# A change to a kernel

A Trainium2 kernel in Tile. Each change is traced through the code before it is run; then its result is given, and at the end why.

## The inputs

From the reference program:

~~~python
D_MODEL = 1024
BATCH = 1
SEQ = 1024
DEPTH = 1
PLE_DIM = 256
HEAD_DIM = 64
FOX_HEADS = 8
SB_HEADS = 8
FOX_WIDTH = FOX_HEADS * HEAD_DIM
SB_WIDTH = SB_HEADS * HEAD_DIM
D_FF = 2816
Q_BLOCK = 128
EPS = 1e-6
FORGET_BIAS_INIT = 2.0
IN_SIZES = (FOX_WIDTH, FOX_WIDTH, FOX_WIDTH, FOX_HEADS, SB_WIDTH, SB_WIDTH, SB_WIDTH, D_MODEL, D_MODEL)
IN_WIDTH = 3 * FOX_WIDTH + FOX_HEADS + 3 * SB_WIDTH + 2 * D_MODEL
kernel_name = "hybrid_fox_stickbreak_macaron_ple"
_drawn_inputs = setup_inputs
def setup_inputs(seed: int = 0) -> dict:
    key = jax.random.key(seed)
    ks = jax.random.split(key, 24)
    def w(k, shape, fan_in):
        return jax.random.normal(k, shape, jnp.float32) * (fan_in ** -0.5)
    def gain(k, shape):
        return 1.0 + 0.05 * jax.random.normal(k, shape, jnp.float32)
    L = DEPTH
    return {
        "x": jax.random.normal(ks[0], (BATCH, SEQ, D_MODEL), jnp.float32),
        "p": jax.random.normal(ks[1], (DEPTH, BATCH, SEQ, PLE_DIM), jnp.float32),
        "ffn1_norm": gain(ks[2], (L, D_MODEL)),
        "ffn1_w_gate": w(ks[3], (L, D_MODEL, D_FF), D_MODEL),
        "ffn1_w_up": w(ks[4], (L, D_MODEL, D_FF), D_MODEL),
        "ffn1_w_down": w(ks[5], (L, D_FF, D_MODEL), D_FF),
        "mix_norm": gain(ks[6], (L, D_MODEL)),
        "w_in": w(ks[7], (L, D_MODEL, IN_WIDTH), D_MODEL),
        "forget_bias": FORGET_BIAS_INIT + 0.1 * jax.random.normal(ks[8], (L, FOX_HEADS), jnp.float32),
        "q_norm": gain(ks[9], (L, HEAD_DIM)),
        "k_norm": gain(ks[10], (L, HEAD_DIM)),
        "w_branch_fox": w(ks[11], (L, FOX_WIDTH, D_MODEL), FOX_WIDTH),
        "w_branch_sb": w(ks[12], (L, SB_WIDTH, D_MODEL), SB_WIDTH),
        "w_out": w(ks[13], (L, D_MODEL, D_MODEL), D_MODEL),
        "ffn2_norm": gain(ks[14], (L, D_MODEL)),
        "ffn2_w_gate": w(ks[15], (L, D_MODEL, D_FF), D_MODEL),
        "ffn2_w_up": w(ks[16], (L, D_MODEL, D_FF), D_MODEL),
        "ffn2_w_down": w(ks[17], (L, D_FF, D_MODEL), D_FF),
        "ple_norm": gain(ks[18], (L, D_MODEL)),
        "w_ple_gate": w(ks[19], (L, D_MODEL, D_MODEL), D_MODEL),
        "w_ple_proj": w(ks[20], (L, PLE_DIM, D_MODEL), PLE_DIM),
    }
def setup_inputs(seed=0):
    import zlib
    import numpy as np
    out = dict(_drawn_inputs(seed))
    spreads = {}
    factors = {'ffn1_norm': 2.688,
     'forget_bias': 33.536,
     'q_norm': 7.221,
     'k_norm': 7.121,
     'ffn2_norm': 3.37,
     'ple_norm': 56.208}
    for name, (base, spread) in spreads.items():
        noise = np.random.default_rng([zlib.crc32(name.encode()), seed]).standard_normal(out[name].shape)
        drawn = base * np.exp(spread * noise) if base else spread * noise
        out[name] = __import__('jax').numpy.asarray(drawn.astype(out[name].dtype))
    for name, factor in factors.items():
        out[name] = (out[name] * factor).astype(out[name].dtype)
    return out
~~~

## The kernel

This version passes the check below. Parts that the changes do not touch are left out, as marked.

~~~python
from contextlib import ExitStack
from itertools import chain as seq, islice
import types
import concourse.bass as bass
import concourse.tile as tile
from concourse import mybir
from concourse._compat import with_exitstack
from concourse.masks import make_identity
F32 = mybir.dt.float32
F32R = mybir.dt.float32r
BF16 = mybir.dt.bfloat16
AF = mybir.ActivationFunctionType
# ... lines 13 to 15 left out
P = 128
S = 1024
# ... lines 18 to 22 left out
HD = 64
# ... lines 24 to 26 left out
PSUM = {"sc": 3, "pt": 2, "av": 1, "pf": 2}
BUFS = {"X": 2, "H": 4, "RAW": 2, "WH": 3, "WL": 3, "T": 6, "GF": 2, "RN": 2,
        "Q": 2, "KH": 2, "KL": 2, "Y": 2, "PT": 4}
# ... lines 30 to 37 left out
):
    nc = tc.nc
    cp = ctx.enter_context(tc.tile_pool(name="const", bufs=1))
    st = ctx.enter_context(tc.tile_pool(name="stats", bufs=4))
    sb = ctx.enter_context(tc.tile_pool(name="sb", bufs=2))
    pp = ctx.enter_context(tc.tile_pool(name="pp", bufs=2, space=bass.MemoryType.PSUM))
    dp = ctx.enter_context(tc.tile_pool(name="dram", bufs=1, space=bass.MemoryType.DRAM))
    uid = [0]
    def nm(s):
        uid[0] += 1
        return f"{s}_{uid[0]}"
    def slot(tag, shape, dt=F32):
        pad = -shape[-1] % 16
        t = sb.tile([*shape[:-1], shape[-1] + pad], dt, tag=tag, bufs=BUFS[tag], name=nm(tag))
        return t[:, :, :shape[-1]] if pad else t
    def stat(shape, tag, bufs=4):
        return st.tile(shape, F32, tag=tag, bufs=bufs, name=nm(tag))
    ring = [0, 0, 0]
    def bank(tag):
        return pp.tile([P, 512], F32, tag=tag, bufs=PSUM[tag], name=nm("ps"))
    def ps1():
        ring[0] += 1
        return bank(("pt", "pf", "pt", "pf")[ring[0] % 4])
    def ps2():
        ring[1] += 1
        return bank(("sc", "sc", "sc", "av")[ring[1] % 4])
    last = {}
    manual = [False]
    def pe(ins):
        order("pe", ins)
    def order(key, ins):
        prev = last.get(key)
        if prev is not None and not manual[0]:
            tc.add_manual_dep(ins.ins, prev.ins.name, NOSYNC, reason="order")
        last[key] = ins
    def f(ap):
        return ap.bitcast(F32)
    def run(steps):
        for _ in steps:
            pass
    def weave(steps, side):
        done = 0
        for _ in steps:
            done += 1
            for call in side.pop(done, ()):
                call()
        assert not side
    def split(hi, lo, src, eng_hi, eng_lo, ordered=False):
        a = nc.scalar.copy(hi, src) if eng_hi is nc.scalar else eng_hi.tensor_copy(hi, src)
        b = eng_lo.tensor_sub(lo, src, f(hi))
        if ordered:
            order("act" if eng_hi is nc.scalar else "dve", a)
            order("dve", b)
# ... lines 91 to 100 left out
    def wsplit(raw, nk, n, tags=("WH", "WL"), eng_lo=nc.gpsimd):
        hi = whigh(raw, nk, n, tags[0])
        return hi, wlow(raw, hi, nk, n, tags[1], eng_lo)
    def whigh(raw, nk, n, tag):
        hi = slot(tag, [P, nk, n], F32R)
        order("wh", nc.scalar.copy(hi[:], raw[:]))
        return hi
    def wlow(raw, hi, nk, n, tag, eng_lo=nc.gpsimd):
        lo = slot(tag, [P, nk, n], F32R)
        if nk == 1:
            parts = [(slice(None), slice(None), slice(i * n // 2, (i + 1) * n // 2)) for i in range(2)]
        else:
            parts = [(slice(None), slice(i * nk // 2, (i + 1) * nk // 2)) for i in range(2)]
        for part in parts:
            ins = eng_lo.tensor_sub(lo[part], raw[part], f(hi[part]))
            if eng_lo is nc.gpsimd:
                order("wl", ins)
# ... lines 118 to 135 left out
    yd = dp.tile([8, 2, P, S], F32, name="y_pairs")
# ... lines 137 to 139 left out
    def scratch():
        return {"t": [slot("PT", [P, 2, 512]) for _ in range(2)], "n": 0}
    def norm_begin(X, i, half, q, tags=("Q", "Q", "KH", "KH")):
        return {"x": X, "g": gains[:, i, :], "half": half, "q": q, "tags": tags, "w": {}}
    def norm_sq(N, k, eng=nc.gpsimd):
# ... lines 145 to 153 left out
        add = lambda eng: eng.tensor_add(N["acc"], N["acc"], d)
        if eng is None:
            return lambda: add(nc.vector)
        add(eng)
    def norm_sum(N, ps):
        acc = N.pop("acc")
# ... lines 160 to 166 left out
    def norm_row(N, ps):
        rs = N.pop("r")
# ... lines 169 to 180 left out
    def norm_high(N, k):
        if "B" not in N:
            N["B"] = [slot("H", [P, 2, 4, 512], F32R) for _ in range(2)]
        nc.scalar.copy(N["B"][k // 4][:, 0, k % 4, :], N["x"][:, k, :])
# ... lines 185 to 189 left out
    def spread(gB):
        ones = slot("T", [1, P])
        nc.vector.memset(ones[:], 1.0)
        banks = [bank("sc") for _ in range(2)]
# ... lines 194 to 198 left out
    def busy(n):
        if not zero:
            zero.append(slot("T", [P, 512], BF16))
            nc.vector.memset(zero[0][:], 0.0)
            return
        ps = bank("av")
        for _ in range(n):
            pe(nc.tensor.matmul(ps[:], zero[0][:, 0:P], zero[0][:], start=True, stop=True))
    def rows_stat(N, t, tag, first=False):
# ... lines 208 to 214 left out
        else:
            nc.gpsimd.tensor_scalar(ss[:], ss[:], EPS, None, ALU.add)
        nc.gpsimd.tensor_tensor(rs[:], ss[:], mhalf[:, 0:1], ALU.pow)
    def rows_mul(N, t):
        nc.vector.scalar_tensor_tensor(N["h"][t][:], N["x"][:, t, :], N["r"].pop(t)[:], N["g"][:], ALU.mult, ALU.mult)
# ... lines 220 to 224 left out
    def rows_high(N, t, new_bank):
        cs = slice(t * P, (t + 1) * P)
        N["v"] = N.get("v", {})
        N["v"][t] = [turn(N["h"][t], b, new_bank()) for b in range(2)]
        for b in range(2):
            nc.scalar.copy(N["B"][b][:, 0, :, cs], N["v"][t][b])
    def rows_low(N, t):
        cs = slice(t * P, (t + 1) * P)
        for b, v in enumerate(N["v"].pop(t)):
            nc.vector.tensor_sub(N["B"][b][:, 1, :, cs], v, f(N["B"][b][:, 0, :, cs]))
# ... lines 235 to 272 left out
    def up_step(N, X, dst, F, i, t):
# ... lines 274 to 282 left out
        elif i == 5:
            if t == 0:
                norm_sum(N[0], bank("pt"))
            elif t == 2:
                norm_row(N[0], bank("pf"))
# ... lines 288 to 291 left out
        elif i == 6:
            finished(X, dst, 1, t)
            if t == 0:
                norm_mul(N[0], 7)
                N[0]["q"]["t"].append(slot("Y", [P, 2, 512]))
# ... lines 297 to 299 left out
            N[0]["adds"].append(norm_sq(N[1], t, None))
            for k in ((0, 1, 2), (3, 4), (5, 6), (7,))[t]:
                norm_low(N[0], k)
            if t == 3:
                for add in N[0].pop("adds"):
                    add()
    def up_first(N, F):
# ... lines 307 to 310 left out
        norm_sum(N[1], bank("sc"))
# ... lines 312 to 317 left out
        norm_row(N[1], bank("av"))
# ... lines 319 to 335 left out
    UP_TAGS = {"raw": {0: ("GF", "RN"), 1: ("WH", "WH"), 2: ("RAW", "RAW"), 3: ("WH", "WH"), 4: ("KH", "KL")}, "sum": {1: "WH", 2: "KL", 3: "KL"}, "hl": ("WL", "WL", "WL", "KL") + ("PT",) * 4 + ("WL", "WL", "WL", "PT"), "B": HOMES}
# ... lines 337 to 346 left out
    def make_down(wdown, hid, chunks, scale, sum_tags):
# ... lines 348 to 354 left out
        def wd_block(c, k, dh, tags):
            out = []
            for (j0, j1), tag in zip(pairs(c), tags):
                t = slot(tag, [P, 2, 512])[:, 0:j1 - j0, :]
                nc.sync.dma_start(t, wdown[k][:, j0:j1, dh * 512:dh * 512 + 512])
                out.append(t)
# ... lines 361 to 375 left out
        def load_hid(c, i, held=None):
            raw = A_[c, i] = []
            tags = (("GF", "RN"), ("KH", "KL"), ("Q", "Q"))[(7 * c + i) % 3]
            for (j0, j1), tag in zip(pairs(c), tags):
                if held is not None and j1 == chunks[c][1]:
# ... lines 381 to 383 left out
                raw.append(t)
            if held is not None:
                raw.append(held)
# ... lines 387 to 393 left out
        def prep(c, i):
            wt = D_[c, *((0, 0), (1, 0), ("t2",), ("t1",), (1, 1), (0, 1), (1, 0))[i]]
            for which, src in ((1, wt), (0, A_.pop((c, i), ()))):
# ... lines 397 to 406 left out
        def product(c, i, X):
            g = 0 if i in (0, 2, 5, 6) else 1
            fresh = i in (0, 1, 3)
            if fresh:
                groups[g] = [bank(t) for t in (("sc", "sc", "sc", "av"), ("pt", "pf", "pt", "pf"))[g]]
            act, wt = OP.pop((c, i))
# ... lines 413 to 420 left out
            def evict(t):
# ... lines 422 to 424 left out
                else:
                    nc.vector.scalar_tensor_tensor(xs, groups[g][t][:], scale, xs, ALU.mult, ALU.add)
# ... lines 427 to 439 left out
    def make_up(N, src, nm_, tags, first_fn, first_done=None, over=None):
# ... lines 441 to 447 left out
        def part(n, m):
            r = W[n]["r"]
            one, two = slice(0, P), slice(P, 256)
# ... lines 451 to 453 left out
        def plain(f_, half, parts=(0, 1), out=True):
            if parts[0] == 0:
                bank_of["plain", f_] = bank(("pt", "pf")[f_])
            ps = bank_of["plain", f_]
            i = 12 * parts[0]
            for kh in parts:
# ... lines 460 to 466 left out
        def silu(f_, half):
            if 0 not in E:
                E[0] = [slot(t, [P, 2, 512]) for t in ("GF", "RN")]
            nc.scalar.activation(E[0][f_][:, half, :], bank_of.pop(("plain", f_))[:], first_fn)
# ... lines 471 to 483 left out
        def prep(n, m, eng=nc.vector):
# ... lines 485 to 488 left out
            tag = tags["hl"][k] if k < len(tags["hl"]) else tags.get("cycle", ("WL", "WL", "WL", "Q", "Q", "PT"))[k % 6]
# ... lines 490 to 499 left out
        def product(n, m, cols=slice(0, 512)):
            key = (n, {1: "b", 6: "b", 7: "b", 4: "b", 2: "a", 5: "d", 3: "d"}[m])
            if m in (1, 2, 5):
                bank_of[key] = bank({"b": "sc", "a": "pt", "d": "pf"}[key[1]])
# ... lines 504 to 527 left out
        def pieces(m, a, j):
            t = B[m]
            if not isinstance(t, list):
                return [(slice(0, 4), cut(t, a, j))]
            if rows():
                return [(slice(2 * i, 2 * i + 2), t[2 * a + i][:, :, j * P:(j + 1) * P]) for i in range(2)]
            return [(slice(0, 1), t[2 * a + j // 2][:, j % 2:j % 2 + 1, :])]
        def high(m, j, src):
            for ks, hi in pieces(m, 0, j):
                nc.scalar.copy(hi, src[:, ks] if len(src.shape) == 3 and src.shape[1] > 1 else src)
        def low(m, j, src, eng=nc.vector):
            for (ks, hi), (_, lo) in zip(pieces(m, 0, j), pieces(m, 1, j)):
                eng.tensor_sub(lo, src[:, ks] if src.shape[1] > 1 else src, f(hi))
# ... lines 541 to 554 left out
        def combo_a(j):
# ... lines 556 to 559 left out
            if rows():
                C["w", j] = slot(tags["w"][j], [P, 2, 4, P])
                for i in range(2):
                    C["turn"] = C.get("turn", 0) + 1
                    nc.scalar.copy(w(j, i), turn(N[1]["h"][j], i, bank(("pf", "av", "pf", "sc", "pt", "av", "pt", "sc")[C["turn"] - 1])))
# ... lines 565 to 631 left out
    def ffn(N, wg, wu, wd, resid, hid, tags, entry, tail):
# ... lines 633 to 639 left out
        def evict(n, m, ps):
            up, j = n % 2, n // 2
            if m == 1:
                E[n] = [slot(t, [P, 2, 512]) for t in tags.get("E", {}).get(n, (("GF", "RN"), ("Y", "Y"))[up])]
            e1, e2 = E[n]
            if m == 1:
                nc.scalar.copy(e1[:, 0, :], ps[:])
            elif m == 6:
                nc.scalar.copy(e1[:, 1, :], ps[:])
            elif m == 7:
                nc.scalar.copy(e2[:, 1, :], ps[:])
# ... lines 651 to 676 left out
        down = make_down(wdown, hid, [(0, 4), (4, 7), (7, 11)], 0.5, ("Y", "PT"))
        manual[0] = True
        with tc.manual_schedule():
            U.evict = evict
            entry(U)
            for s, (n, m) in enumerate(seqn):
# ... lines 683 to 686 left out
                if n % 2 and m == (4 if n == 1 else 3) and n < nm_ - 1:
                    hidden_sums(n, ("PT", "PT"))
# ... lines 689 to 700 left out
            X = [slot("X", [P, KD, 512]) for _ in range(2)][::-1]
# ... lines 702 to 707 left out
            for s, (c, i) in enumerate(steps):
# ... lines 709 to 728 left out
                for t in range(4):
# ... lines 730 to 733 left out
                    if final:
                        tail.step(i, t)
# ... lines 736 to 763 left out
    def add_load(cell, fn):
        cell["i"] = len(loads)
        loads.append([cell, fn])
    def weights(cell, ahead=2):
        for i in range(cell["i"] + ahead):
# ... lines 769 to 771 left out
        return cell["w"]
    def fill_bank():
        return bank("pf")
    def wide_bank():
        ring[2] += 1
        return bank(("pf", "sc", "av", "sc", "pf", "sc")[ring[2] % 6])
    def v_units(col, extra, cell, new_bank=fill_bank):
        n = 256 + extra
        add_load(cell, lambda: mix_nat([(col, col + n)], NAT))
        def unit(t):
            weights(cell)
            if t == 0:
                cell["v"] = slot("X", [P, NT, 4, P], F32R)
            ps = new_bank()
            yield from nat_steps(ps, t, cell["w"], n, hT)
            v2 = cell["v"]
            src = ps[:, :256].rearrange("p (h d) -> p h d", h=4)
            split(v2[:, t, :, 0:HD], v2[:, t, :, HD:P], src, nc.scalar, nc.vector)
# ... lines 790 to 792 left out
    def fox_qk_units(pair, cell, tags=NAT, sq_tag="PT", new_bank=fill_bank):
        add_load(cell, lambda: mix_nat([(FQ + pair * P, FQ + pair * P + P), (FK + pair * P, FK + pair * P + P)], tags))
        def unit(t):
            weights(cell)
            if t == 0:
                cell["n"] = [slot("RN", [P, 4, 2, 2, HD]) for _ in range(2)]
                cell["ss"] = [stat([P, 4, 4], "qkss", 4) for _ in range(2)]
            half, q = divmod(t, 4)
            ps = new_bank()
            yield from nat_steps(ps, t, cell["w"], 256, hT)
            N = cell["n"][half]
# ... lines 804 to 806 left out
            nc.scalar.copy(N[:, q].rearrange("p h s d -> p s h d"), src)
            nc.vector.reduce_sum(cell["ss"][half][:, q, :], sq[:].rearrange("p (g d) -> p g d", g=4), axis=AX.X)
            if q == 3:
                ss = cell["ss"][half][:].rearrange("p a b -> p (a b)")
                nc.vector.tensor_scalar(ss, ss, 1.0 / HD, EPS, ALU.mult, ALU.add)
                nc.gpsimd.tensor_tensor(ss, ss, mhalf[:], ALU.pow)
                nv = N[:].rearrange("p a h s d -> p (a h s) d")
                nc.gpsimd.tensor_mul(nv, nv, ss.unsqueeze(2).broadcast_to([P, 16, HD]))
# ... lines 815 to 817 left out
    def fill_stacks(stacks, ps, cs, gain=None):
        Q, KH, KL = stacks
        a, b = slice(0, HD), slice(HD, P)
        if gain is None:
            nc.scalar.copy(KH[:, cs], ps[:])
            nc.vector.tensor_sub(KL[:, cs], ps[:], f(KH[:, cs]))
        else:
            nc.scalar.activation(KH[:, cs], ps[:], AF.Copy, scale=gain[:])
            nc.vector.scalar_tensor_tensor(KL[:, cs], ps[:], gain[:], f(KH[:, cs]), ALU.mult, ALU.subtract)
        for dst, src in ((Q[a, cs], KH[a, cs]), (Q[b, cs], KL[a, cs]), (KH[a, cs], KH[b, cs]), (KL[a, cs], KL[b, cs])):
            nc.sync.dma_start(f(dst), f(src))
    def fox_stack_units(cell, hh, out_cell, new_bank=fill_bank, pause=1.5):
        def unit(half):
            if half == 0:
                out_cell["st"] = new_stacks()
            cs = slice(half * 512, half * 512 + 512)
            N = cell["n"][half]
# ... lines 835 to 838 left out
            fill_stacks(out_cell["st"], ps, cs, gqk)
            yield pause
        return [(0.436 + pause, unit(0)), (0.436 + pause, unit(1))]
    def sb_stack_units(head, out_cell):
        c0 = head * HD
        add_load(out_cell, lambda: wload([kp(win)[:, :, SQ + c0:SQ + c0 + HD], kp(win)[:, :, SK + c0:SK + c0 + HD]], KD, P))
        def unit(half):
# ... lines 846 to 848 left out
            ps = bank("pf")
            yield from feat_steps(ps, half, out_cell["w"])
            fill_stacks(out_cell["st"], ps, slice(half * 512, half * 512 + 512))
        return [(24 * 0.216, unit(0)), (24 * 0.216, unit(1))]
    raw_gates = []
    def g_units(m, new_bank=fill_bank, raw=False):
        cell = {}
        if raw:
            raw_gates.append(m)
        add_load(cell, lambda: wload([kp(win)[:, :, GFOX + m * P:GFOX + m * P + P]], KD, P))
        def unit(half):
            ps = new_bank()
            yield from feat_steps(ps, half, weights(cell))
            g = slot("PT", [P, 512])
            order("act", nc.scalar.copy(g[:], ps[:]) if raw else nc.scalar.activation(g[:], ps[:], AF.Sigmoid))
            nc.sync.dma_start(gd[m, :, half * 512:half * 512 + 512], g[:])
        return [(24 * 0.216, unit(0)), (24 * 0.216, unit(1))]
    def p_units(d, pT, new_bank):
        cell = {}
        add_load(cell, lambda: wload([kp(w_ple_proj[0])[:, :, d * 512:d * 512 + 512]], 2, 512))
        def fetch():
            weights(cell, 1)
            for k in range(2):
                pT[k] = slot("RAW", [P, S])
                nc.sync.dma_start(pT[k][:], p[0, 0, k * P:(k + 1) * P, :])
            return
            yield
        def operand(k):
            if k == 0:
                pT["t"] = slot("X", [P, 2, 2, S], F32R)
            split(pT["t"][:, k, 0, :], pT["t"][:, k, 1, :], pT[k][:], nc.scalar, nc.vector)
            return
            yield
        def unit(t):
            w = weights(cell)
            ps = new_bank()
            m, half = divmod(t, 2)
            n = 0
            for a, b in ((0, 0), (1, 0), (0, 1)):
                for k in range(2):
                    pe(nc.tensor.matmul(ps[:], w[b][:, k, m * P:(m + 1) * P], pT["t"][:, k, a, half * 512:half * 512 + 512], start=(n == 0), stop=(n == 5)))
                    n += 1
                    yield 0.216
            if half == 0:
                cell["o"] = slot("PT", [P, 2, 512])
            o = cell["o"]
            nc.scalar.copy(o[:, half, :], ps[:])
            if half:
                nc.sync.dma_start(pd[4 * d + m], o[:].rearrange("p h n -> p (h n)"))
        units = [(6 * 0.216, unit(t)) for t in range(NT)]
        return [(0.0, fetch())] + [(0.0, operand(k)) for k in range(2)] + units if d == 0 else units
    def forget_logs(wk):
        bB = stat([P, NH], "fbias", 1)
        nc.sync.dma_start(bB[:], forget_bias[0].partition_broadcast(P))
        y = lfs[:]
        nc.vector.tensor_add(y, y, bB[:].unsqueeze(1).broadcast_to([P, NT, NH]))
        y = lfs[:].rearrange("p a b -> p (a b)")
        e, d, s, s2, acc = (wk[:, i, :] for i in range(5))
        nc.scalar.activation(e, y, AF.Abs)
        nc.scalar.activation(e, e, AF.Exp, scale=-1.0)
        nc.vector.tensor_scalar(d, e, 2.0, None, ALU.add)
        nc.vector.reciprocal(d, d)
        nc.vector.tensor_mul(s, e, d)
        nc.vector.tensor_mul(s2, s, s)
        nc.vector.tensor_scalar(acc, s2, 2.0 / 17, 2.0 / 15, ALU.mult, ALU.add)
        for i in range(6, -1, -1):
            nc.vector.tensor_mul(acc, acc, s2)
            nc.vector.tensor_scalar(acc, acc, 2.0 / (2 * i + 1), None, ALU.add)
        nc.vector.tensor_mul(acc, acc, s)
        nc.vector.scalar_tensor_tensor(y, y, 0.0, acc, ALU.min, ALU.subtract)
        run = wk[:, 5, :].rearrange("p (a b) -> p a b", a=NT)
        nc.vector.tensor_copy(run[:, 0, :], lfs[:, 0, :])
        for i in range(1, NT):
            nc.vector.tensor_add(run[:, i, :], run[:, i - 1, :], lfs[:, i, :])
        return run
    def forget_sums(run):
        to = slot("GF", [P, 2, P])
        tri, ones = to[:, 0, :], to[:, 1, :]
        nc.gpsimd.memset(ones, 1.0)
        nc.gpsimd.affine_select(tri, ones, [[1, P]], ALU.is_ge, 0.0, base=0, channel_multiplier=-1)
        ps = [bank("sc"), bank("sc")]
        for i in range(NT):
            o = ps[i // 4][0:NH, (i % 4) * P:(i % 4 + 1) * P]
            if i:
                pe(nc.tensor.matmul(o, run[:, i - 1, :], ones, start=True, stop=False))
            pe(nc.tensor.matmul(o, lfs[:, i, :], tri, start=(i == 0), stop=True))
        fs = slot("PT", [NH, 2, 512])
        for i in range(2):
            nc.scalar.activation(fs[:, i, :], ps[i][0:NH, :], AF.Copy, scale=-1.0)
        nc.sync.dma_start(fd[:], fs[:].rearrange("p a b -> p (a b)"))
    def seg(n):
        return (1, n) if n <= 512 else (2, n // 2)
    def scan(*args):
        order("dve", nc.vector.tensor_tensor_scan(*args))
    def pop(upto=None):
        n = 1 + (len(pend) > 5)
        while pend and (n if upto is None else pend[0][:2] <= upto):
# ... lines 946 to 954 stand in the diff
        fox = step["fox"]
        def row(i):
            n = (i + 1) * P
            na, w = seg(n)
            d0 = n - P
            T = slot("T", [P, S])
            if fox:
                m = stat([P, 3], "m")
                l = stat([P, 1], "l")
                fb = step["fb"]["t"]
                nc.gpsimd.tensor_add(T[:, d0:n], fb[:, d0:n], mask_fox[:])
                nm_ = 0
            else:
                G = slot(("GF", "RN")[i % 2], [P, S])
            for a in range(na) if fox else range(na - 1, -1, -1):
                c0, c1 = a * w, (a + 1) * w
                ps = bank("sc")
                q = Q[:, i * P:(i + 1) * P]
                pe(nc.tensor.matmul(ps[:, :w], q, KH[:, c0:c1], start=True, stop=False))
                pe(nc.tensor.matmul(ps[:, :w], q, KL[:, c0:c1], start=False, stop=True))
                if fox:
                    for x0, x1, add in ((c0, min(c1, d0), fb), (max(c0, d0), c1, T)):
                        if x0 < x1:
                            nc.vector.tensor_tensor_reduce(T[:, x0:x1], add[:, x0:x1], ps[:, x0 - c0:x1 - c0], -1.0, m[:, nm_ - 1:nm_] if nm_ else 3e38, ALU.add, ALU.min, m[:, nm_:nm_ + 1])
                            nm_ += 1
                else:
                    nc.scalar.activation(G[:, c0:c1], ps[:, :w], AF.Sigmoid, scale=-(HD ** -0.5))
                    nc.scalar.activation(T[:, c0:c1], ps[:, :w], AF.Sigmoid, scale=HD ** -0.5)
            if fox:
                nc.scalar.activation(T[:, :n], T[:, :n], AF.Exp, bias=m[:, nm_ - 1:nm_], scale=-1.0, accum_out=l[:])
                nc.vector.reciprocal(l[:], l[:])
                nc.gpsimd.tensor_mul(T[:, :n], T[:, :n], l[:].broadcast_to([P, n]))
            else:
                nc.gpsimd.affine_select(T[:, d0:n], T[:, d0:n], [[-1, P]], ALU.is_ge, 0.0, base=-1, channel_multiplier=1)
                def part(kp, T=T, G=G, n=n, d0=d0):
                    c0 = kp * 256
                    c1 = min(c0 + 256, n)
                    z0 = max(c0, 1)
                    if c1 == n:
                        z1 = max(d0, 1)
                        g = G[:, z1:n][:, ::-1]
                        scan(g, g, mask_sb[:, z1 - d0:P][:, ::-1], 1.0, ALU.mult, ALU.max)
                        if z0 < d0:
                            g = G[:, z0:d0][:, ::-1]
                            scan(g, g, g, G[:, d0:d0 + 1], ALU.mult, ALU.bypass)
                        c1 = n - 1
                    else:
                        g = G[:, z0:c1][:, ::-1]
                        scan(g, g, g, G[:, c1:c1 + 1], ALU.mult, ALU.bypass)
                    nc.gpsimd.tensor_mul(T[:, c0:c1], T[:, c0:c1], G[:, c0 + 1:c1 + 1])
                pend.extend((step["id"], -kp, lambda kp=kp, part=part: part(kp)) for kp in range(step["c"], -1, -1))
                pend.sort(key=lambda e: e[:2])
            step["pr"].append(T)
            fill()
        for i in (2 * step["c"], 2 * step["c"] + 1):
            pop((step["id"] - 2, 0))
            pop()
            flush()
            row(i)
            yield
    def apply(step, fill):
# ... lines 1016 to 1022 stand in the diff
            ps = bank("pt")
            for kb in (2 * kpair, 2 * kpair + 1):
                for j in range(2):
                    if kb == 2 * c + 1 and j == 0:
                        continue
                    col = (kb % 2) * 256 + (j * P if kb < 2 * c + 1 else 0)
                    pe(nc.tensor.transpose(ps[:, col:col + P], step["pr"][j][:, kb * P:(kb + 1) * P], identf[:]))
            pt = slot("PT", [P, 2, 512], F32R)
            high = nc.scalar.copy(pt[:, 0, :width], ps[:, :width])
            if not step["fox"]:
                order("act", high)
            pts[kpair] = pt
            def low():
                ins = nc.vector.tensor_sub(pt[:, 1, :width], ps[:, :width], f(pt[:, 0, :width]))
                if not step["fox"]:
                    order("dve", ins)
# ... lines 1039 to 1044 stand in the diff
                    c0 = (kb % 2) * 256
                    if kb < 2 * c + 1:
                        mm.append((av[:, 0:256], v2[:, kb, hd, :], pt[:, b, c0:c0 + 256]))
                    else:
                        mm.append((av[:, P:256], v2[:, kb, hd, :], pt[:, b, c0:c0 + P]))
            if kpair == c:
                mm = [mm[0], mm[2], mm[3], mm[1]]
            for i, (o, lh, r) in enumerate(mm):
                pe(nc.tensor.matmul(o, lh, r, start=(kpair == c and i == 0), stop=(kpair == 0 and i == 3)))
        def turn_and_scan(kpair):
            low = transposes(kpair)
            pop()
            pop((step["id"], 2 - kpair))
            low()
            flush()
            fill()
        pop((step["id"], 1 - c))
        turn_and_scan(c)
        yield
        for kpair in range(c - 1, -1, -1):
            turn_and_scan(kpair)
            if kpair + 2 <= c:
                values(kpair + 2)
            yield
        if c:
# ... lines 1070 to 1095 stand in the diff
    def mix_start():
        mx["v"], mx["qk"] = {}, {}
        mx["u1"] = v_units(FV + 256, NH, mx["v"], wide_bank)
        tags = (("T", "Y"), ("T", "Y"))
        mx["u2"] = fox_qk_units(FOX_PAIRS[0], mx["qk"], tags, "KH", wide_bank)
        q0 = FOX_PAIRS[0] * P
        pieces = [[kp(win)[:, 4 * kh:4 * kh + 4, a:a + n] for a, n in cols] for cols in (((FV + 256, 256 + NH),), ((FQ + q0, P), (FK + q0, P))) for kh in range(2)]
        raws = {}
        N, Xs = [], []
        def gate_out(n, i, e):
            nc.sync.dma_start(gd[2 * n + i].rearrange("p (h n) -> p h n", h=2), e[:])
        def load_qk(i):
            if i == 0:
                raws["qk"] = [wraw_load(pieces[2 + kh], 4, 256, ("KH", "KL")[kh]) for kh in range(2)]
        cycle = ("WL", "WL", "WL", "Q", "Q", "PT")
        hl = ["WL", "WL", "WL", "KL"] + ["PT"] * 4 + ["WL", "WL", "WL", "PT"]
        hl += [cycle[k % 6] for k in range(12, 7 * NG - 6)] + ["WL", "WH", "WH", "Q"]
        tags_g = {"raw": UP_TAGS["raw"], "sum": UP_TAGS["sum"], "hl": hl,
                  "B": {"12": "H", 3: "H", 5: "X", 6: ("T",) * 4, 7: ("T", "T", "Y", "Y"), 4: "X"}}
        F = make_up(N, lambda n: kp(win)[:, :, GFOX + n * 256:GFOX + n * 256 + 256], NG, tags_g, AF.Sigmoid, gate_out, load_qk)
        E = F.E
        def evict(n, m, ps):
            if m == 1:
                E[n] = [slot(t, [P, 2, 512]) for t in ("GF", "RN")]
            e1, e2 = E[n]
            if m == 1:
                nc.scalar.copy(e1[:, 0, :], ps[:])
            elif m == 6:
                nc.scalar.copy(e1[:, 1, :], ps[:])
            elif m == 7:
                nc.scalar.copy(e2[:, 1, :], ps[:])
                nc.vector.tensor_add(e2[:, 1, :], e2[:, 1, :], F.bank_of[n, "d"][:])
                nc.scalar.activation(e2[:, 1, :], e2[:, 1, :], AF.Sigmoid)
            elif m == 2:
                nc.vector.tensor_add(e1[:, 0, :], e1[:, 0, :], ps[:])
            elif m == 3:
                nc.vector.tensor_add(e1[:, 1, :], e1[:, 1, :], ps[:])
                nc.scalar.activation(e1[:], e1[:], AF.Sigmoid)
                gate_out(n, 0, e1)
            elif m == 4:
                nc.scalar.activation(e2[:, 0, :], ps[:], AF.Sigmoid)
                gate_out(n, 1, e2)
        F.evict = evict
        def begin(i, X):
            if not Xs:
                Xs.extend(X)
            up_begin(N, X, 0, F, i)
        def end():
            up_first(N, F)
            seqn = up_order(NG)
            L = len(seqn)
            for s, (n, m) in enumerate(seqn):
                evict(n, m, F.product(n, m))
                F.begin(s)
                if s + 4 < L:
                    F.prep(*seqn[s + 4])
                if s == L - 16:
                    raws["v"] = [wraw_load(pieces[kh], 4, 256 + NH, "PT") for kh in range(2)]
                elif s == L - 5:
                    mx["v"]["w"] = [wsplit(raws["v"][kh], 4, 256 + NH, ("T", "WL")) for kh in range(2)]
                elif s == L - 2:
                    mx["qk"]["w"] = [wsplit(raws["qk"][kh], 4, 256, tags[kh]) for kh in range(2)]
            for cell in loads[:2]:
                cell[1] = None
            B0, B1 = N[0]["B"], (F.B["12"], F.B[3])
            hT.extend([lambda a, k: B0[k // 4][:, a, k % 4, :], lambda a, k: B1[k // 4][:, a, k % 4, :]])
            for _, g in mx["u1"]:
                run(g)
        return types.SimpleNamespace(begin=begin, step=lambda i, t: up_step(N, Xs, xd, F, i, t), end=end)
    def attention():
        fox_pairs = FOX_PAIRS
        vf1, vf0, vs0, vs1 = mx["v"], {}, {}, {}
        qk = [mx["qk"]] + [{} for _ in range(3)]
        stacks = [{} for _ in range(16)]
        def fst(h, *to):
            return fox_stack_units(qk[h // 2], h % 2, stacks[h], *to)
        def sst(h):
            return sb_stack_units(h - 8, stacks[h])
        def run_all(units):
            for _, g in units:
                run(g)
        def mix(u, v):
            k = len(v) // len(u)
            r = []
            for i, a in enumerate(u):
                r.append(a)
                r += v[i * k:(i + 1) * k if i < len(u) - 1 else len(v)]
            return r
        u1, u2 = mx["u1"], mx["u2"]
        pT = {}
        turn_ = [0]
        def any_bank():
            turn_[0] += 1
            return (ps1, ps2)[turn_[0] % 2]()
        p0, p1 = p_units(0, pT, any_bank), p_units(1, pT, any_bank)
        wk = slot("KL", [P, 6, NT * NH])
        sums = forget_logs(wk)
        run_all(p0[:1] + u2)
        forget_sums(sums)
        f0 = fst(0, any_bank)
        run_all(f0[:1] + p0[1:7] + f0[1:] + p0[7:] + p1)
        qk1, vx = fox_qk_units(fox_pairs[1], qk[1]), v_units(FV, 0, vf0)
        uq2, g12 = fox_qk_units(fox_pairs[2], qk[2]), g_units(12, raw=True)
        uq3, vy = fox_qk_units(fox_pairs[3], qk[3]), v_units(SV, 0, vs0)
        g13, s8, s9 = g_units(13, raw=True), sst(8), sst(9)
        vz, s10, s11 = v_units(SV + 256, 0, vs1), sst(10), sst(11)
        s12, g14, s13 = sst(12), g_units(14), sst(13)
        s14, g15, s15 = sst(14), g_units(15), sst(15)
        fox_branch = fox_branch_units()
        f = [fst(h) for h in range(1, 8)]
        fill = [mix(f[0], qk1[:7]),
                qk1[7:] + vx[:1] + f[1][:1] + vx[1:4] + f[1][1:],
                mix(f[2], vx[4:] + uq2[:3]),
                uq2[3:] + g12[:1] + f[3][:1] + g12[1:] + f[3][1:],
                mix(f[4], uq3[:6]),
                uq3[6:] + vy[:1] + f[5][:1] + vy[1:4] + f[5][1:],
                mix(f[6], vy[4:] + g13[:1]),
                g13[1:] + s8,
                s9 + vz[:2],
                vz[2:5] + s10,
                vz[5:] + s11,
                s12 + g14[:1],
                g14[1:] + s13,
                s14 + g15[:1],
                s15[:1] + g15[1:] + s15[1:],
                fox_branch[:5]]
        fbs = [{} for _ in range(8)]
        def load_fb(h):
            if h < 8:
                head = fox_pairs[h // 2] * 2 + h % 2
                fbs[h]["t"] = slot("GF", [P, S])
                nc.sync.dma_start(fbs[h]["t"][:], fd[head].partition_broadcast(P))
        load_fb(0)
        ys = {}
        prev = []
        for h in range(16):
            fox = h < 8
            if h % 2 == 0:
                idx = fox_pairs[h // 2] if fox else 4 + (h - 8) // 2
                ys[h // 2] = {"t": slot("Y", [P, S]), "idx": idx}
            head = ys[h // 2]["idx"] % 4 * 2 + h % 2
            v = (vf1, vf0, vs0, vs1)[h // 4]
            load_fb(h + 1)
            total = sum(u[0] for u in fill[h])
            state = [0.0, 0.0, 0]
            share = (0.27, 0.19, 0.27, 0.27)
            gens = [u[1] for u in fill[h]]
            def take(last=False):
                state[0] += total * share[state[2]] / (7, 8, 5, 6)[state[2]]
                while gens and (last or state[1] < state[0]):
                    cost = next(gens[0], None)
                    if cost is None:
                        gens.pop(0)
                    else:
                        state[1] += cost
            for c in range(4):
                load_y(*Y_AT.get((h, c), ()))
                step = {"fox": fox, "c": c, "head": head, "st": stacks[h], "v": v, "y": ys[h // 2], "last": h == 15, "id": 4 * h + c}
                if fox:
                    step["fb"] = fbs[h]
                state[2] = c
# ... lines 1257 to 1262 stand in the diff
                prev.append(step)
            take(True)
# ... lines 1265 to 1271 stand in the diff
            cs = slice(half * 512, half * 512 + 512)
            split(yT[1][0][:, 3, cs], yT[1][1][:, 3, cs], yt[:, cs], nc.scalar, nc.vector)
    yT = []
    A = []
    Y_AT = {(13, 0): (0, 0, range(4)), (14, 2): (0, 1, range(4)), (15, 0): (1, 0, range(4, 6)), (15, 1): (1, 1, range(4, 6)), (15, 2): (1, 0, (6,)), (15, 3): (1, 1, (6,))}
    def load_y(g=None, b=None, ks=()):
        if g is None:
            return
        if len(yT) == g:
            yT.append([None, None])
        if yT[g][b] is None:
            yT[g][b] = slot("H" if g or b else "X", [P, 4, S], F32R)
        for k in ks:
            nc.sync.dma_start(f(yT[g][b][:, k % 4, :]), yd[k, b])
    def branch_steps(ps, g, m, half, w):
        i = 0
        for k in range(4):
            for a, b in ((0, 0), (0, 1), (1, 0)):
                pe(nc.tensor.matmul(ps[:], w[a][:, k, :], yT[g][b][:, k, half * 512:half * 512 + 512], start=(i == 0), stop=(i == 11)))
                i += 1
                yield 0.216
    def gated(dst, ps, gate, m, half):
        nc.sync.dma_start(dst, gd[gate * KD + m, :, half * 512:half * 512 + 512])
        nc.vector.tensor_mul(dst, dst, ps[:])
    def fox_branch_units():
        cells = [{} for _ in range(5)]
        for m in range(5):
            add_load(cells[m], lambda m=m: wload([kp(w_branch_fox[0])[:, :, m * P:(m + 1) * P]], 4, P))
        def unit(m, half):
            if half == 0:
                A.append(slot(("Q", "KH", "KL", "Y", "GF")[m], [P, S]))
            a = A[m]
            ps = bank("pf")
            yield from branch_steps(ps, 0, m, half, weights(cells[m]))
            gated(a[:, half * 512:half * 512 + 512], ps, 0, m, half)
        return [(12 * 0.216, unit(m, half)) for m in range(5) for half in range(2)]
    N = []
    xs = x[0].rearrange("(k p) n -> k p n", p=P)
    def first_entry(F):
        X = [slot("X", [P, 4, D]) for _ in range(2)]
        def load_x(t):
            nc.sync.dma_start(X[t // 4][:, t % 4, :], x_rows[0, t * P:(t + 1) * P, :])
        load_x(0)
        nc.scalar.activation(stat([P, 1], "ss")[:], mhalf[:, 0:1], AF.Silu)
        gB = slot("PT", [P, D])
        nc.scalar.dma_start(gB[0:1, :], ffn1_norm[0].unsqueeze(0))
        N.append(rows_begin(X[0], gB))
        N.append(rows_begin(X[1], gB))
        N[0]["B"] = [slot("H", [P, 2, 4, 512], F32R) for _ in range(2)]
        busy(0)
        busy(8)
        spread(N[0]["g"])
        for t in range(1, 4):
            load_x(t)
        F.load(0)
        for t in range(4, NT):
            load_x(t)
        F.load(1)
        for i, gain in enumerate((mix_norm, ffn2_norm, ple_norm)):
            nc.sync.dma_start(gains[:, i, :], gain[0])
        for t in range(4):
            rows_stat(N[0], t, ("PT", "WL", "WL", "PT")[t], True)
            rows_mul(N[0], t)
        busy(10)
        rows_high(N[0], 0, ps1)
        rows_high(N[0], 1, ps1)
        rows_low(N[0], 0)
        F.prep(0, 1)
        rows_high(N[0], 2, ps2)
        rows_low(N[0], 1)
        rows_high(N[0], 3, ps2)
        rows_low(N[0], 2)
        rows_stat(N[1], 0, "Y")
        rows_low(N[0], 3)
        F.prep(0, 2)
        rows_stat(N[1], 1, "Y")
        F.plain(0, 0, (0,))
        rows_mul(N[1], 0)
        rows_stat(N[1], 2, "PT")
        rows_mul(N[1], 1)
        F.prep(0, 5)
        rows_stat(N[1], 3, "PT")
# ... lines 1354 to 1396 left out
    tags = {"raw": {1: ("KH", "KL")}, "sum": {}, "w": ("Q", "Q", "KH", "KL"), "E": {3: ("T", "T")}, "hl": ("WL", "WL", "WL", "WH") + ("PT",) * 4 + ("WL", "WL", "WL", "PT", "WL", "WL", "WL", "WH", "Q", "PT"), "B": {"12": "X", 3: ("T",) * 4, 5: "H", 6: "H", 7: "X", 4: "X"}}
    ffn(N, ffn1_w_gate, ffn1_w_up, ffn1_w_down, xs, ad[0], tags, first_entry, mix_start())
    gqk = cp.tile([P, 1], F32, name="gqk")
    nc.sync.dma_start(gqk[0:HD, :], q_norm[0].unsqueeze(1))
    nc.sync.dma_start(gqk[HD:P, :], k_norm[0].unsqueeze(1))
    nc.vector.tensor_scalar(gqk[0:HD, :], gqk[0:HD, :], HD ** -0.5, None, ALU.mult)
# ... lines 1403 to 1406 left out
    for m in range(5, KD):
        w = wload([kp(w_branch_fox[0])[:, :, m * P:(m + 1) * P]], 4, P)
        A.append(slot(("RN", "Q", "KH")[m - 5], [P, S]))
        for half in range(2):
            ps = bank(("sc", "sc", "sc", "pf", "pt", "pf")[2 * (m - 5) + half])
            run(branch_steps(ps, 0, m, half, w))
            gated(A[m][:, half * 512:half * 512 + 512], ps, 0, m, half)
    oproj = make_down(w_out[0].rearrange("(j k p) n -> k p j n", k=2, p=P), od, [(0, 4)], 1.0, ("WH", "PT"))
    Xm = [slot("X", [P, KD, 512]) for _ in range(2)][::-1]
# ... lines 1416 to 1423 left out
    for m in range(KD):
# ... lines 1425 to 1430 left out
        if m == 4:
            oproj.wd_block(0, 0, 0, ("Y", "Y"))
# ... lines 1433 to 1444 left out
        if m % 2 and m < KD - 1:
            nc.sync.dma_start(od[m // 2, :, 1:3, :], g[:])
            block_sums(od[m // 2], gs[m - 1], g, ("PT", "PT"))
        w = nw
    N = []
    def second_entry(F):
# ... lines 1451 to 1455 left out
        s12 = block_sums(od[3], gs[6], gs[7], ("PT", "PT"), nc.vector)
# ... lines 1457 to 1480 left out
    def ple_start():
        N, Xs, T = [], [], {}
        tags_p = {"raw": UP_TAGS["raw"], "sum": UP_TAGS["sum"], "hl": UP_TAGS["hl"], "cycle": ("WL", "WL", "WL", "PT", "PT", "PT"),
# ... lines 1484 to 1487 left out
        def finish(n, i, h=slice(0, 2), cols=slice(0, 512), add_in_dma=True):
            e = E[n][i][:, h, cols]
            nc.vector.tensor_mul(e, e, T[n, i][:, h, cols])
            if add_in_dma:
                nc.gpsimd.dma_start(e, xe[2 * n + i].rearrange("p (h n) -> p h n", h=2)[:, h, cols], accum_op=ALU.add)
# ... lines 1493 to 1495 left out
        def store(n, i, h=slice(0, 2), cols=slice(0, 512)):
# ... lines 1497 to 1499 left out
        h0, h1 = slice(0, 1), slice(1, 2)
        def evict(n, m, ps):
            if m == 1:
                E[n] = [slot(t, [P, 2, 512]) for t in ({2: ("Y", "Y"), 3: ("KH", "KH")}.get(n, ("GF", "RN")))]
            e1, e2 = E[n]
            if m == 1:
                nc.scalar.copy(e1[:, 0, :], ps[:])
            elif m == 6:
                nc.scalar.copy(e1[:, 1, :], ps[:])
            elif m == 7:
                nc.scalar.copy(e2[:, 1, :], ps[:])
# ... lines 1511 to 1516 left out
            elif m == 3:
                nc.vector.tensor_add(e1[:, 1, :], e1[:, 1, :], ps[:])
                hs = h1 if n == 3 else slice(0, 2)
# ... lines 1520 to 1523 left out
        late = (slice(0, 512), False)
        AT = {6: [(fetch, 1, 0, "Q"), (fetch, 1, 1, "WH")], 7: [(finish, 0, 0)], 8: [(finish, 0, 1), (fetch, 3, 0, "Q", True), (fetch, 2, 1, "T")],
              9: [(fetch, 3, 0, "T"), (fetch, 3, 1, "KL", True)], 10: [(finish, 1, 0)], 11: [(finish, 1, 1), (fetch, 3, 1, "Q"), (store, 0, 0)], 12: [(store, 0, 1)],
              13: [(finish, 2, 1), (fetch, 2, 0, "RAW"), (fetch, 2, 0, "RAW", True)], 14: [(finish, 3, 0, h0, *late), (store, 1, 0)], 15: [(store, 1, 1)],
              16: [(finish, 3, 1, h1, *late)], 17: [(store, 2, 1), (finish, 2, 0, slice(0, 2), *late), (finish, 3, 0, h1, *late)]}
# ... lines 1529 to 1532 left out
        def end():
# ... lines 1534 to 1544 left out
            for cols in (slice(0, 256), slice(256, 512)):
# ... lines 1546 to 1548 left out
        return types.SimpleNamespace(begin=begin, step=lambda i, t: up_step(N, Xs, xe, F, i, t), end=end)
# ... lines 1550 to 1554 left out
def kernel(**inputs):
# ... lines 1556 to 1562 left out
    for name in _INS:
# ... lines 1564 to 1570 left out
        args.append(nc.dram_tensor(f"in_{name}_dram", a.shape, _mybir.dt.from_np(a.dtype), kind="ExternalInput").ap())
    for i, (shape, dtype) in enumerate(_OUTS):
        dt = _mybir.dt.from_np(_np.dtype(dtype))
        args.append(nc.dram_tensor(f"out_{i}_dram", shape, dt, kind="ExternalOutput").ap())
# ... lines 1575 to 1579 left out
~~~

## The check

Each version is built for the chip and then run in the instruction-level simulator with its race detector on. The run must end, and the outputs must be finite and agree with the reference within bounds. A version can fail by a data race, a semaphore race, a deadlock, NaN or inf, wrong values, a read of memory that it has not written, or a refusal by the build. The simulator fills memory that was never written with NaN and refuses most reads of bytes that still belong to an earlier tile. Tile gives a tile its slot at its first write; tiles of one tag take their slots in the order in which the code first writes them, while other ready work may be reordered; a deadlock over slots is found when the kernel is built.

## Change 1, to the kernel above

~~~diff
--- before.py
+++ after.py
@@ -946,9 +946,13 @@
             pend.pop(0)[2]()
             n -= 1
     pend, late = [], []
+    held = []
     def flush():
-        while late:
-            late.pop(0)()
+        for call in [late.pop(0) for _ in late[:]]:
+            call()
+    def settle():
+        while held:
+            held.pop(0)()
     def scores(step, fill):
         step["pr"] = []
         Q, KH, KL = step["st"]["st"]
@@ -1016,7 +1020,7 @@
         c = step["c"]
         v2 = step["v"]["v"]
         hd = step["head"] % 4
-        av = bank("av")
+        cell = []
         pts = {}
         def transposes(kpair):
             width = 512 if kpair < c else 384
@@ -1039,6 +1043,9 @@
             return low
         def values(kpair):
             pt = pts[kpair]
+            if not cell:
+                cell.append(bank("av"))
+            av = cell[0]
             mm = []
             for kb in (2 * kpair, 2 * kpair + 1):
                 for b in range(2):
@@ -1070,26 +1077,30 @@
             values(1)
         fill()
         fill()
-        values(0)
         Y = step["y"]
         hh = step["head"] % 2
         ys = Y["t"][hh * HD:(hh + 1) * HD, c * 256:(c + 1) * 256]
-        nc.scalar.copy(ys, av[HD:P, :256])
         def add():
-            ins = nc.vector.tensor_add(ys, av[0:HD, :256], ys)
+            ins = nc.vector.tensor_add(ys, cell[0][0:HD, :256], ys)
             if not step["fox"]:
                 order("dve", ins)
             if hh == 1 and c % 2 and not step["last"]:
-                cs = slice(c // 2 * 512, c // 2 * 512 + 512)
-                hi = slot("PT", [P, 512], F32R)
-                a = nc.scalar.copy(hi[:], Y["t"][:, cs])
-                b = nc.vector.tensor_sub(Y["t"][:, cs].bitcast(F32R), Y["t"][:, cs], f(hi[:]))
-                if not step["fox"]:
-                    order("act", a)
-                    order("dve", b)
-                nc.sync.dma_start(yd[Y["idx"], 0][:, cs], f(hi[:]))
-                nc.sync.dma_start(yd[Y["idx"], 1][:, cs], Y["t"][:, cs])
-        late.append(add)
+                late.append(parts)
+        def parts():
+            cs = slice(c // 2 * 512, c // 2 * 512 + 512)
+            hi = slot("PT", [P, 512], F32R)
+            a = nc.scalar.copy(hi[:], Y["t"][:, cs])
+            b = nc.vector.tensor_sub(Y["t"][:, cs].bitcast(F32R), Y["t"][:, cs], f(hi[:]))
+            if not step["fox"]:
+                order("act", a)
+                order("dve", b)
+            nc.sync.dma_start(yd[Y["idx"], 0][:, cs], f(hi[:]))
+            nc.sync.dma_start(yd[Y["idx"], 1][:, cs], Y["t"][:, cs])
+        def rest():
+            values(0)
+            nc.scalar.copy(ys, cell[0][HD:P, :256])
+            late.append(add)
+        held.append(rest)
     FOX_PAIRS = [2, 3, 0, 1]
     mx = {}
     NG = 6
@@ -1257,6 +1268,7 @@
                 rows = scores(step, take)
                 turns = apply(prev.pop(0), take) if len(prev) == 2 else iter(())
                 next(rows)
+                settle()
                 run(islice(turns, (1, 2, 1, 1)[c]))
                 run(rows)
                 run(turns)
@@ -1265,7 +1277,9 @@
         rest = seq(*[g for _, g in fox_branch[5:]])
         for step in prev:
             run(apply(step, lambda: run(islice(rest, 6))))
-        flush()
+            settle()
+        while late:
+            flush()
         run(rest)
         yt = ys[7]["t"]
         for half in range(2):
~~~

### Trace

1. The hunks, in order.
 - Hunk 1: adds a list `held`. `flush` now runs only the entries present at its start. `settle` drains `held`.
 - Hunk 2: in `apply`, `av = bank("av")` becomes an empty `cell`. Tag "av" has one PSUM buffer (`PSUM = {... "av": 1 ...}`).
 - Hunk 3: `values` calls `bank("av")` on its first use in a step.
 - Hunk 4: `values(0)`, the scalar copy into `ys` and the queueing of `add` move into `rest`, put in `held`. The split and store part of `add` becomes `parts`, queued in `late`. Touched: "av", "PT", "Y", `yd`.
 - Hunk 5: `settle()` after `next(rows)` in the head loop.
 - Hunk 6: after the loop, `settle()` follows each of the last two `apply` runs, then `while late: flush()`.

2. Hunk 1: can `flush` lose or repeat an entry? `[late.pop(0) for _ in late[:]]` iterates a copy and pops that many. An `add` that appends `parts` leaves it for the next flush. `while late: flush()` at the end takes it. Nothing is lost.

3. Hunks 2 and 3: who writes the av bytes before the first read? For c=0, `if c:` skips `values(1)`, so `values(0)` in `rest` creates the bank, with start=(kpair == c and i == 0) true. For c=3, `values(3)` is first, at kpair=1, and carries start. `rest` reads `cell[0]` only after its own `values(0)`. The closures bind a fresh `cell` per `apply` call. Operands keep their kinds: PE into PSUM, then ScalarE and VectorE reads, with one PSUM tensor input in `tensor_add`. Legal.

4. Hunk 5, a first trip. Steps lag by two. At h=0, c=2, `prev` has length 2 and `apply` of (0,0) starts. `next(rows)` runs row 4; `settle` finds nothing. Then `turn_and_scan(0)`, the second row and the rest of `turns` follow, and `held` becomes [rest(0,0)]. At h=0, c=3: `next(rows)`, then `settle` runs rest(0,0): `values(0)` creates the av bank, the copy reads it, and `late` is [add]. `apply` of (0,1) then starts: `turn_and_scan(1)` calls `flush`, which emits `add`, the last reader. Only later does `if c: values(1)` ask for the next av bank. All accessors of the old bank come before the first write of the new one. This trip is sound.

5. A middle trip with c=3 applied (loop c=1). `settle` emits the rest of the (h-1, 2) step, and `turn_and_scan(3)` flushes its `add`. `values(3)` comes after `turn_and_scan(1)`. The order again holds: old `values(0)`, copy, add, then new bank.

6. PT slots (4): does keeping `pts[0]` into the next row exhaust the tag? By then the other pt tiles of that step have had their `values`, since `values(1)` is issued before the last two fills. One tile stays pending, and the PT tiles taken by printed fill units or by `parts` have readers emitted right with them. In `apply`, at most three pt tiles are pending together, for c=3 at kpair 1 and again at kpair 0, and for c=2 at kpair 0. `settle` has by then released the previous `pts[0]`. `parts` is taken by the second row's flush, when only one or two pt tiles are live: loop c=0 applies c=2 and stops after one turn, and loop c=2 applies c=0. No cycle appears there.

7. `yd` and `load_y`: does a load get issued before the stores? Pair index 6 covers heads 12 and 13. (13,3) is applied at (14,1), settled at (14,2), its `add` flushed in the first turn of that trip, and `parts` flushed before row 5 of that trip. The load is at `(15, 2)`, later. Indices 4 and 5 were stored by head 12, before `(15, 0)`. This closes.

8. Y tiles (2): pair k's first write now comes at its loop c=3. The preceding pair's `parts` is emitted one trip earlier, at c=2. Two tiles suffice.

9. Hunk 6, the last trips. At h=15, c=3, `prev` is [(15,1), (15,2)]. `apply` of (15,1) is taken. `settle()` after `next(rows)` runs rest(15,0). `run(turns)` then finishes (15,1): `values(1)` has written an av bank, and `held.append(rest)` leaves rest(15,1) waiting. `prev.append(step)` gives [(15,2), (15,3)] and `take(True)` drains the fills. The loop ends with `held` = [rest(15,1)].

10. Is rest(15,1) settled before the next `apply`? The printed lines after the loop are `rest = seq(...)`, then `for step in prev:` with `run(apply(step, ...))` first and `settle()` second. No row is taken and no `settle` stands between. The outer name `rest` is only the branch chain, so the inner `rest` in `held` is unaffected and still waiting.

11. Following `apply` of (15,2), c=2. `turn_and_scan(2)`: transposes; its `flush` finds no add of (15,1), since that is queued only inside rest(15,1). kpair=1: a turn, and 3 <= 2 is false. kpair=0: a turn, then 2 <= 2 is true, so `values(2)` runs. `cell` is empty, `bank("av")` is called, and the first matmul of this new tile is emitted. With one buffer it must wait for the release of the (15,1) tile. That release depends on all accessors of the old tile, among them `values(0)` of (15,1), the ScalarE copy and the VectorE `add`. All three are emitted only after this whole `apply` has run.

12. Could the scheduler run the old `values(0)` first, since its operands are ready? Every matmul goes through `pe`, and `order` adds `tc.add_manual_dep(ins.ins, prev.ins.name, ...)` when `manual[0]` is false. The old `values(0)` matmuls then follow, through the chain, the `values(2)` matmul that waits for the slot. The cycle: new `values(2)` waits for av's release, the release waits for old `values(0)`, and old `values(0)` waits for new `values(2)`. The line that resets `manual[0]` after `ffn` is left out. If it stayed true, no such edges would exist; but the `order` calls in attention have a purpose only with it false.

13. Can this be a silent overwrite instead, with both tiles in one bank? Tile gives a slot only after release, so the new tile does not take live bytes. The result is a wait that cannot end, met as the build schedules, before any value is computed.

14. The last `apply`, (15,3), would come after `settle` has drained both waiting rests, and even then the add of (15,2) would be flushed in its first turn. Only the handover from the head loop to the tail is out of order.

15. Weighing. Inside the loop the deferral is consistent: `settle` and one `flush` always precede the new av tile. At the tail, rest(15,1) is left behind `values(2)` of (15,2) on a one-buffer tag with a chained PE order. This fault does not depend on timing. The forecast is a deadlock over the "av" slot, found at build. The remaining doubt lies in the unseen reset of `manual[0]`.

Verdict before the run: it deadlocks (chance of passing: 4 in 100).

### Result

The version deadlocked.

~~~text
DeadlockException: Deadlock detected!
Tile X_2002_13321 (needed by I-13432, InstDMACopy from kernel.py::241) is waiting for a slot of tag 'X' of pool 'sb' (bufs=2); all of that tag's slots are held by X_1479_10221, X_1755_11906.
Tile Y_2042_13526 (needed by I-13527, InstDMACopy from kernel.py::359) is waiting for a slot of tag 'Y' of pool 'sb' (bufs=2); all of that tag's slots are held by Y_1821_12275, Y_1965_13056.
Tile WH_1991_13247 (needed by I-13248, InstTensorCopy from kernel.py::106) is waiting for a slot of tag 'WH' of pool 'sb' (bufs=3); all of that tag's slots are held by WH_1949_12958, WH_1968_13060, WH_1985_13209.
Tile ps_1970_13071 (needed by I-13072, InstMatmult from kernel.py::1060) is waiting for a slot of tag 'av' of pool 'pp' (bufs=1); all of that tag's slots are held by ps_1957_12998.
Tile RAW_2005_13325 (needed by I-13326, InstDMACopy from kernel.py::98) is waiting for a slot of tag 'RAW' of pool 'sb' (bufs=2); all of that tag's slots are held by RAW_1990_13245, RAW_1996_13283.
Tile Q_2038_13515 (needed by I-13516, InstDMACopy from kernel.py::1433) is waiting for a slot of tag 'Q' of pool 'sb' (bufs=2); all of that tag's slots are held by Q_1891_12662, Q_1993_13252.
Tile T_2046_13562 (needed by I-13563, InstDMACopy from kernel.py::1433) is waiting for a slot of tag 'T' of pool 'sb' (bufs=6); all of that tag's slots are held by T_1939_12917, T_1951_12967, T_2004_13323, T_2008_13332, T_2016_13375, T_2024_13423.
If the tiles on a line above must be live at the same time, raise bufs= for their tag or give some of them another tag.
  line 1589, in kernel: with _tile.TileContext(nc) as tc:
~~~

## Trying a fix

Steps 9 to 12 found it: `ps_1970_13071`, needed at line 1060, is the (15,2) "av" tile; `ps_1957_12998`, holding the single slot (`bufs=1`), is that of (15,1). The repair must settle `rest(15,1)` before the tail's first `apply`.

~~~diff
--- before.py
+++ after.py
@@ -1276,4 +1276,5 @@
             take(True)
         rest = seq(*[g for _, g in fox_branch[5:]])
+        settle()
         for step in prev:
             run(apply(step, lambda: run(islice(rest, 6))))
~~~

The added `settle()` emits the old `values(0)` and copy and queues `add`; the first `turn_and_scan(2)` flushes it before `values(2)` asks for "av". The existing `settle()` does the same between the last two steps. One PT tile is freed earlier, so no count grows. The other waiting tiles all carry later numbers and look like followers. A fault hidden behind the deadlock, in values or in left-out tail lines, remains the small risk. Chance of passing: 90 in 100.

The patched version passed the check.

The pass confirms that the added `settle()` ends the deadlock and that the tail then runs clean in the simulator; the patched version was not run on a chip. It cures the fault. It gives up the deferral of one `rest`, that of (15,1), past the start of the tail; the head loop keeps the change. The pass alone does not name the edge that closed the wait, and no hunk was tested alone.

## Why change 1 failed

A new tile of a one-buffer tag gets its slot only after every accessor of the old tile, so no accessor of the old tile may be ordered, through an engine's chain or through its data, behind the first write of the new tile. The message states the slot half; the code supplies `"av": 1` and the `order` edges.

Before the change, `apply` itself emitted `values(0)` and the copy and queued `add`. The next `flush` then ran it before any new `values`: in the loop the `flush()` ahead of the next trip's first row, in the tail the one in the next step's first `turn_and_scan`.

On a chip. The build stops while the instructions are being ordered, so no program exists and nothing reaches a chip.

The trace in hindsight. Steps 9 to 11 decide it, and they hold: `held` still has `rest` of (15,1) when the tail's first `apply` reaches `values(2)`. The message supports step 13, a wait with no overwrite. Step 12 rested on a left-out line, the reset of `manual[0]`; the deadlock makes the chained order likely and names no edge. The patched version agrees with steps 4 to 8: it leaves the order inside the loop as it was and adds one `settle()` ahead of the tail.

To carry over. When a loop body's last accesses to a one-buffer tile are deferred to a list drained in the next trip, check each place where the loop hands over to a tail: where a manual dependency chain fixes the engine's order, the drain must stand before the first write of the next tile of that tag.
